# A change to a kernel

A Trainium2 kernel in raw Bass. Each change is traced through the code before it is run; then its result is given, and at the end why.

## The inputs

From the reference program:

~~~python
D_MODEL = 1024
BATCH = 1
SEQ = 256
DEPTH = 2
D_CONV_A = 512
CONV_A_WIDTH = 3
D_CONV_B = 512
CONV_B_WIDTH = 31
N_HEADS = 16
HEAD_DIM = 64
D_ATTN = N_HEADS * HEAD_DIM
BLOCK_Q = 128
N_GROUPS = 4
EXPERTS_PER_GROUP = 8
N_EXPERTS = N_GROUPS * EXPERTS_PER_GROUP
TOP_K = 2
D_EXPERT = 512
ROW_CHUNK = 256
LN_EPS = 1e-5
DEEPNORM_ALPHA = (2 * DEPTH) ** 0.25
DEEPNORM_BETA = (8 * DEPTH) ** -0.25
N_EVEN = (DEPTH + 1) // 2
N_ODD = DEPTH // 2
D_IN_EVEN = 3 * D_CONV_A + 2 * D_CONV_B
D_MIX_EVEN = D_CONV_A + D_CONV_B
RMS_EPS = 1e-6
ROPE_THETA = 500000.0
SSD_HEAD_DIM = 64
SSD_D_INNER = D_MODEL
SSD_HEADS = SSD_D_INNER // SSD_HEAD_DIM
SSD_GROUPS = 4
SSD_D_STATE = 128
SSD_CONV = 4
SSD_CHUNK = 256
SSD_CONV_DIM = SSD_D_INNER + 2 * SSD_GROUPS * SSD_D_STATE
DIL_PAIRS = ((128, 1), (512, 4), (2048, 16))
DIL_HEAD_DIM = 64
DIL_HEADS_PER_GROUP = 8
DIL_HEADS = DIL_HEADS_PER_GROUP * len(DIL_PAIRS)
DIL_QKV = DIL_HEADS * DIL_HEAD_DIM
MOBA_HEAD_DIM = 64
def setup_inputs(seed=0):
    out = dict(first_inputs(seed))
    for name, value in second_inputs(seed + 1).items():
        if name != "x":
            out[name + "_2"] = value
    return out
def setup_inputs(seed=0):
    import zlib
    import numpy as np
    out = dict(_drawn_inputs(seed))
    spreads = {}
    factors = {'even_conv_b_bias': 3.97,
     'even_norm_b_b': 7.411,
     'router_group_b': 8.0,
     'router_expert_b': 6.291,
     'even_conv_b_2': 6.188,
     'even_q_norm_2': 8.0,
     'even_k_norm_2': 8.0,
     'odd_norm_w_2': 5.751,
     'odd_q_norm_2': 8.0,
     'odd_k_norm_2': 8.0}
    for name, (base, spread) in spreads.items():
        noise = np.random.default_rng([zlib.crc32(name.encode()), seed]).standard_normal(out[name].shape)
        drawn = base * np.exp(spread * noise) if base else spread * noise
        out[name] = jnp.asarray(drawn.astype(out[name].dtype))
    for name, factor in factors.items():
        out[name] = (out[name] * factor).astype(out[name].dtype)
    return out
~~~

## The kernel

This version passes the check below. Parts that the changes do not touch are left out, as marked.

~~~python
from contextlib import ExitStack
import numpy as np
import concourse.bass as bass
from concourse import mybir
F32 = mybir.dt.float32
I32 = mybir.dt.int32
ALU = mybir.AluOpType
ACT = mybir.ActivationFunctionType
AX = mybir.AxisListType.X
P = 128
TOK = 256
D = 1024
KT = D // P
ALPHA = 4 ** 0.25
LN_EPS, RMS_EPS = 1e-5, 1e-6
# ... lines 16 to 18 left out
QUADS = EXPERTS // QUAD
# ... lines 20 to 22 left out
QUAD_CHUNKS = 3 * QUAD
# ... lines 24 to 28 left out
RING = 6
SLOT_WORDS = 4096
ARENA = 15800
STAGE_CHUNKS = [7, QUAD_CHUNKS * QUADS, 8, QUAD_CHUNKS * QUADS, 19, 10]
BASE = [sum(STAGE_CHUNKS[:n]) for n in range(len(STAGE_CHUNKS))]
CONV, MOE0, STICK, MOE1, SSD, MOBA = range(6)
TURNS = ["x0", "x1", "x2", "x3", "h4", "qk0", "y4", "qk1", "qk2", "h5", "qk3", "qk4"]
# ... lines 36 to 91 left out
def build(nc, a, out, first=0, last=5):
    on = range(first, last + 1)
    turns = [n for n in TURNS if int({"x": n[1:], "h": n[1:], "y": n[1:], "q": "4" if n in
             ("qk0", "qk1", "qk2") else "5"}[n[0]]) in on]
    turn = {n: k for k, n in enumerate(turns)}
    base, at = {}, 0
    for n in on:
        base[n] = at
        at += STAGE_CHUNKS[n]
    ctx = ExitStack()
    with ctx:
# ... lines 103 to 105 left out
        def sem(name):
            if name not in sems:
                sems[name] = ctx.enter_context(nc.semaphore(name))
            return sems[name]
# ... lines 110 to 112 left out
        x_w = sb("x_tok", 2 * D)
        xT_w = sb("xT", KT * TOK)
        ln_w = sb("ln_rows", 2 * D)
        arena = sb("arena", ARENA)
        ps = ctx.enter_context(nc.psum_tensor("ps", [P, 8, 512], F32))
# ... lines 118 to 123 left out
        class Region:
            def __init__(self, at=0, whole=None, size=ARENA):
                self.at, self.whole, self.size = at, arena if whole is None else whole, size
# ... lines 127 to 134 left out
        lnr = ln_w[:, :].rearrange("p (r c) -> p r c", r=2)
# ... lines 136 to 140 left out
        stats = sm(24, "p (t n s) -> p t n s", t=2, n=2)
        mv = sm(4, "p (t s) -> p t s", t=2)
        rstd = sm(2, "p (t s) -> p t s", t=2)
# ... lines 144 to 164 left out
        cnt_i = sb("cnt_i", 1, I32)
        root_w = sb("root_w", 3 * TOK)
        x_in = sem("x_in")
        const_in = sem("const_in")
        ln_in = sem("ln_in")
        w_in = [sem(f"w_in{s}") for s in range(RING)]
# ... lines 171 to 185 stand in the diff
            def add(self, ins):
                ins.then_inc(self.sem, 1)
                self.n += 1
            def settle(self):
                if self.n:
                    self.eng.wait_ge(self.sem, self.n)
            def settle_but(self, n):
                self.eng.wait_ge(self.sem, self.n - n)
            def run(self, ins):
                self.add(ins)
                self.settle()
# ... lines 197 to 214 left out
        yg = r(D)
# ... lines 216 to 218 left out
        sk_v = r(2 * D, "p (t c) -> p t c", t=2)
# ... lines 220 to 224 left out
        ss_z = r(2 * D, "p (t c) -> p t c", t=2)
        ss_pad = r(2 * 4 * (TOK + 3), "p (b m t) -> p b m t", b=2, m=4)
        ss_x = r(2 * D, "p (t c) -> p t c", t=2)
# ... lines 228 to 230 left out
        ss_y = r(2 * D, "p (t c) -> p t c", t=2)
# ... lines 232 to 236 left out
        def sq_words(n):
            at = 0 if n == 0 and SSD in on else 4096
            return arena[:, at:at + D]
        def rope_words(n):
            at = D + (0 if n == 0 and SSD in on else 4096)
            return arena[:, at:at + 512].rearrange("p (n t h j) -> p n t h j", n=4, t=2, h=8)
        r = Region(6144)
        at_qk = r(2 * D, "p (t c) -> p t c", t=2)
        r = Region(6144 + 2 * 4 * (TOK + 3))
        at_qkT = r(KT * TOK, "p (k t) -> p k t", k=KT)
        at_o_words = r(4 * D)
        at_oT = at_o_words[:, 0:3 * D].rearrange("p (g k t) -> p g k t", g=3, k=4)
        at_g4 = at_o_words[:, 3 * D:4 * D].rearrange("p (k t) -> p k t", k=4)
        at_g5 = at_o_words[:, 2 * D:4 * D].rearrange("p (k t) -> p k t", k=8)
        at_p = ln_w[:, 0:2 * HEAD_COLS].rearrange("p (h c) -> p h c", h=2)
# ... lines 252 to 258 stand in the diff
        head_v, head_y, head_w = (stat(32 * n, 32, g=2, t=2) for n in range(3))
        at_nmx = stat(96, 16, t=2)
        at_mx, at_den, at_wt = (stat(112 + 48 * n, 48, g=3, t=2) for n in range(3))
        at_em, at_ed = (stat(256 + 48 * n, 48, g=3, t=2) for n in range(2))
        at_lm, at_ls = stat(352, 16, t=2), stat(368, 16, t=2)
        def layer_no(stage):
            return sum(s in on for s in (MOE0, MOE1) if s <= stage)
        def g_no(n):
            return n if SSD in on else n - 3
        def taken(n):
            n = n if SSD in on else n + 3
            return (0, 3, 6, 10, 14)[n] - (0 if SSD in on else 10)
        def qk_turn(n):
            return f"qk{n if SSD in on else n + 3}"
# ... lines 273 to 278 left out
        out_v = out[0].rearrange("(t p) c -> p t c", p=P)
        def streamed(stage):
            if stage == CONV:
# ... lines 282 to 284 left out
            if stage == STICK:
                return [(8, cols(a["odd_w_qkv"][0], 512 * c)) for c in (0, 2, 4, 1, 3, 5)] + \
                    [(4, rows(a["odd_w_o"][0], c)) for c in range(2)]
            if stage == SSD:
# ... lines 289 to 298 left out
        def _(sp):
            sp.dma_start(x, a["x"][0].rearrange("(t p) c -> p t c", p=P)).then_inc(x_in, 16)
            def load(g, wide, src):
                if g >= RING:
                    sp.wait_ge(chunk_done, g - RING + 1)
                dst = (slot8 if wide == 8 else slot4)[g % RING]
                sp.dma_start(dst, src).then_inc(w_in[g % RING], 16)
# ... lines 306 to 309 left out
            def experts(stage, layer):
                b0 = base[stage]
                for j in range(QUAD_CHUNKS):
                    load(b0 + j, 4, expert_chunk(layer, 0, j))
                with sp.Fori(1, QUADS) as i:
                    for j in range(QUAD_CHUNKS):
                        g = b0 + j
                        sp.wait_ge(chunk_done, i * QUAD_CHUNKS + (g - RING + 1))
                        sp.dma_start(slot4[g % RING], expert_chunk(layer, i, j))\
                            .then_inc(w_in[g % RING], 16)
                sp.wait_ge(sem(f"m{layer}_counted"), 1)
                n = sp.value_load(cnt_i[0:1, :], min_val=0, max_val=TOK)
                more_chunk = sem(f"m{layer}_more_chunk")
                with sp.If(n > SLOTS):
                    sp.wait_ge(chunk_done, b0 + QUAD_CHUNKS * QUADS)
                    with sp.Fori(0, ROUNDS - 1) as rnd:
                        with sp.If(n - rnd * SLOTS > SLOTS):
                            with sp.Fori(0, QUADS) as i:
                                for j in range(QUAD_CHUNKS):
                                    if j % RING == 0:
                                        sp.wait_ge(more_chunk, rnd * (QUAD_CHUNKS * QUADS)
                                                   + i * QUAD_CHUNKS + (j + 1))
                                    sp.dma_start(slot4[(b0 + j) % RING], expert_chunk(layer, i, j))\
                                        .then_inc(sem(f"m{layer}_more_in"), 16)
                    sp.wait_ge(sem(f"m{layer}_more_over"), 1)
            for stage in on:
                if stage in (MOE0, MOE1):
                    experts(stage, stage // 2)
# ... lines 338 to 346 stand in the diff
            def rotate(grp, gains):
                mul = ALU.mult
                for w in range(2):
                    pool.wait_ge(sem("head_y"), 2 * grp + w + 1)
                    v, y, u = head_v[:, w], head_y[:, w], head_w[:, w]
                    step.run(pool.tensor_tensor(u, v, y, mul))
# ... lines 353 to 363 left out
                    step.settle()
# ... lines 365 to 367 left out
                    step.settle()
                    x1, x2 = qk[:, :, :, 0:8], qk[:, :, :, 8:16]
# ... lines 370 to 372 left out
                    for n, (a_, f) in enumerate(((x1, cos), (x2, sin), (x2, cos), (x1, sin))):
                        step.add(pool.tensor_tensor(part[:, n], a_, f, mul))
                    step.settle()
                    step.add(pool.tensor_tensor(x1, part[:, 0], part[:, 1], ALU.subtract))
                    step.add(pool.tensor_tensor(x2, part[:, 2], part[:, 3], ALU.add))
                    step.settle()
                    pool.sem_inc(sem("at_qk"), 1)
            pool.wait_ge(const_in, 32)
            for n, stage in enumerate(on):
# ... lines 382 to 388 stand in the diff
                if stage == CONV:
                    four, mul = [P, 4, TOK], ALU.mult
                    wa = Q("conv_a").rearrange("p (m k) -> p m k", k=CONV_A)
                    step.run(pool.memset(cv_apad[:, :, 0:CONV_A - 1], 0.0))
                    pool.wait_ge(sem("cv_a_out"), 2)
                    step.run(pool.tensor_tensor(cv_apad[:, :, CONV_A - 1:], cv_a[:, 0], cv_a[:, 1],
                                                mul))
                    for k in range(CONV_A):
                        tap = wa[:, :, k:k + 1].broadcast_to(four)
                        src = cv_apad[:, :, k:k + TOK]
                        step.run(pool.tensor_tensor(cv_a[:, 0] if k else cv_y, src, tap, mul))
# ... lines 400 to 402 left out
                    pool.tensor_tensor(cv_mixT[:, 0:4, :], cv_a[:, 2], cv_y, mul)\
                        .then_inc(sem("cv_ya"), 1)
                if stage == STICK:
                    for pr in range(SB_PAIRS):
                        sp = sk_sp[:, pr % 2]
                        pool.wait_ge(sem("sk_sp"), pr + 1)
# ... lines 409 to 414 stand in the diff
                    pool.wait_ge(sem("ss_y_taken"), 1)
                    for t in range(2):
                        pool.tensor_tensor(ss_y[:, t], ss_y[:, t], ss_z[:, t], ALU.mult)\
                            .then_inc(sem("ss_gated"), 1)
                    y4 = ss_y.rearrange("p t (q c) -> p (t q) c", q=4)
                    pool.wait_ge(sem("ss_rstd"), 1)
                    pool.tensor_tensor(y4, y4, ss_ss.unsqueeze(2).broadcast_to([P, 8, 256]),
                                       ALU.mult).then_inc(sem("ss_y"), 1)
                    rotate(1, gains)
                    rotate(2, gains)
                if stage == MOBA:
                    rotate(g_no(3), gains)
# ... lines 427 to 435 stand in the diff
                                           src[:, t, k * P:(k + 1) * P], ident)
                    ins.then_inc(transposed, 1)
            def wait_T(name):
                pe.wait_ge(moved_T, 4 * (turn[name] + 1))
            def channels(g, b0):
                arrive(pe, g)
# ... lines 442 to 447 left out
                ins.then_inc(chunk_done, 1)
            def tokens(g, b0):
# ... lines 450 to 455 left out
                ins.then_inc(chunk_done, 1)
            def residual(scale, tiles=(0, 1)):
                for t in tiles:
# ... lines 459 to 461 left out
            def output_tile(g0, n_chunks, mixT, scale, c, t):
# ... lines 463 to 466 left out
                w = slot4[(g0 + c) % RING]
                for n in range(2):
                    for k in range(4):
                        ins = pe.matmul(bank(2 * t + n), mixT[:, 4 * c + k, t * P:(t + 1) * P],
                                        w[:, k, n * 512:(n + 1) * 512], start=False,
                                        stop=(c == n_chunks - 1 and k == 3),
# ... lines 473 to 478 stand in the diff
                        before(c, t)
# ... lines 480 to 487 stand in the diff
                pe.wait_ge(sem("cv_sig"), 1)
                channels(g + 2, 4)
                pe.wait_ge(sem("cv_gated"), 1)
                channels(g + 3, 6)
                pe.wait_ge(sem("cv_a_out"), 1)
                channels(g + 4, 4)
# ... lines 494 to 509 left out
            def moe_round(tag, rnd, first_g, chunk, arrived):
                def s(name):
                    return sem(f"{tag}_{name}")
                def gather(half):
                    for k in range(4):
                        for t in range(2):
                            kk = 4 * half + k
                            ins = pe.matmul(ps[:, 6 + half, k * P:(k + 1) * P],
                                            x[:, t, kk * P:(kk + 1) * P],
# ... lines 519 to 525 left out
                with pe.Fori(0, QUADS) as i:
# ... lines 527 to 576 left out
                    pe.wait_ge(s("yg_moved"), i * 2 + (n2 * 2 + 2))
                    pe.wait_ge(s("back_moved"), i + (n2 + 1))
                    for t in range(2):
                        for n in range(2):
                            ins = pe.matmul(bank(2 * t + n), back[:, t * P:(t + 1) * P],
                                            yg[:, n * 512:(n + 1) * 512], start=False,
# ... lines 583 to 590 stand in the diff
                    for k in range(KT):
                        ins = pe.matmul(ps[:, 4, t * 36:(t + 1) * 36], xT[:, k, t * P:(t + 1) * P],
                                        rw[:, layer, k, :], start=(k == 0), stop=(k == KT - 1))
                ins.then_inc(sem("logits"), 1)
                residual(C("alpha"))
                pe.wait_ge(sem("chosen"), layer_no(stage))
# ... lines 597 to 602 left out
                b0 = base[stage]
                def arrived(eng, i, j):
                    g = b0 + j
                    eng.wait_ge(w_in[g % RING], i * (16 * QUAD_CHUNKS // RING)
                                + 16 * (g // RING + 1))
                moe_round(f"m{layer}", 0, b0, chunk_done, arrived)
                pe.wait_ge(sem(f"m{layer}_counted"), 1)
                n = pe.value_load(cnt_i[0:1, :], min_val=0, max_val=TOK)
                with pe.If(n > SLOTS):
                    pe.sem_inc(sem(f"m{layer}_more_chunk"), 1)
                    with pe.Fori(0, ROUNDS - 1) as rnd:
                        with pe.If(n - rnd * SLOTS > SLOTS):
                            def more(eng, i, j):
                                if j % RING == 0:
                                    eng.wait_ge(sem(f"m{layer}_more_in"),
                                                rnd * (16 * QUAD_CHUNKS * QUADS)
                                                + i * (16 * QUAD_CHUNKS) + 16 * (j + RING))
                            moe_round(f"m{layer}_more", rnd, b0, sem(f"m{layer}_more_chunk"), more)
# ... lines 621 to 628 stand in the diff
                pe.wait_ge(sem("sk_taken"), 1)
                tokens(g + 2, 4)
                units = [(c, part) for c in (3, 4, 5) for part in range(2)]
                def fill():
                    c, part = units.pop(0)
                    if part == 0:
# ... lines 635 to 647 left out
                    if part == 1:
                        ins.then_inc(chunk_done, 1)
# ... lines 650 to 714 left out
            def half(kind, g, part, b):
# ... lines 716 to 732 left out
                if part == 1:
                    ins.then_inc(chunk_done, 1)
# ... lines 735 to 743 left out
            def attention(grp, ahead, extra=None):
# ... lines 745 to 749 left out
                def fill():
                    if units:
                        half(*units.pop(0), 0)
                    elif extra:
                        extra.pop(0)()
                def scores(pr):
# ... lines 756 to 758 left out
                    for hh in range(2):
                        h = 2 * pr + hh
                        p0, b = 64 * hh, 2 + hh
                        q = at_qkT[p0:p0 + 64, h // 2, :]
                        k = at_qkT[p0:p0 + 64, 4 + h // 2, :]
# ... lines 764 to 797 left out
                    fill()
                    if pr:
                        mix(pr - 1)
                    turn_p(pr)
                fill()
                mix(3)
# ... lines 804 to 811 stand in the diff
                    for k in range(KT):
                        ins = pe.matmul(ps[:, 0, t * 16:(t + 1) * 16], xT[:, k, t * P:(t + 1) * P],
                                        dw[:, k, :], start=(k == 0), stop=(k == KT - 1))
                ins.then_inc(sem("ss_dt"), 1)
                for c in range(4):
                    if c >= 2:
# ... lines 818 to 883 left out
                def before(c, t):
# ... lines 885 to 889 left out
                        weights_T(1, 6)
                    elif (c, t) == (1, 1):
                        pe.wait_ge(sem("at_wT_used"), 1)
                        weights_T(2, 4)
                    elif (c, t) == (2, 0):
                        pe.wait_ge(sem("at_mixT"), 1)
# ... lines 896 to 903 stand in the diff
                        half(kind, g + n, part, 4 + 2 * (n % 2))
                no = 1 if SSD in on else 0
                attention(g_no(3), [(kind, g + 4 + n) for n, kind in enumerate("qkv")])
                def first_weights():
                    pe.wait_ge(sem("at_weighed"), no + 1)
                    pe.wait_ge(sem("at_proj"), projected[0])
# ... lines 910 to 920 left out
            run = {CONV: conv_mixers, MOE0: lambda: experts(MOE0, 0), STICK: stick_breaking,
                   MOE1: lambda: experts(MOE1, 1), SSD: ssd_dilated, MOBA: block_attention}
            for stage in on:
                run[stage]()
        @block.scalar
        def _(act):
# ... lines 927 to 935 stand in the diff
                act.wait_ge(chunk_done, g + 1)
            def root(n):
                roots[0] += 1
                act.wait_ge(sem("squares"), roots[0])
                y = root_w[:, TOK:TOK + n]
                step.run(act.activation(y, root_w[:, 0:n], ACT.Ln))
                act.activation(y, y, ACT.Exp, scale=-0.5).then_inc(sem("roots"), 1)
            def two_banks(b):
                return ps[:, b:b + 2, :]
            def conv_mixers():
                g = base[CONV]
                move_T("x0", xT)
                done(g)
                act.activation(cv_sig.rearrange("p (b c) -> p b c", b=2), two_banks(4),
                               ACT.Sigmoid).then_inc(sem("cv_sig"), 1)
                for c in range(3):
                    done(g + 2 + c)
                    act.activation(cv_a[:, c].rearrange("p (b m) t -> p b (m t)", b=2),
                                   two_banks(4 + 2 * (c % 2)), ACT.Copy)\
                        .then_inc(sem("cv_a_out"), 1)
                root(TOK)
                act.wait_ge(sem("cv_normed"), 1)
                for m in range(4):
# ... lines 959 to 965 stand in the diff
                n1, n2 = rnd * (QUADS + 1), rnd * QUADS
                def move_xg(count):
                    act.wait_ge(s("gathered"), count)
                    act.activation(xg[:, 4:8, :], ps[:, 7, :].rearrange("p (k s) -> p k s", k=4),
                                   ACT.Copy).then_inc(s("xg_moved"), 1)
                move_xg(n1 * 2 + 1)
# ... lines 972 to 988 left out
            def experts(stage, layer):
                move_T(f"x{stage}", xT)
                act.wait_ge(sem("shifted"), layer_no(stage))
                act.activation(ge, ge_m, ACT.Exp).then_inc(sem("g_exp"), 1)
                act.wait_ge(sem("gap"), layer_no(stage))
                act.activation(dexp[:, :, 0], gap, ACT.Exp).then_inc(sem("d_exp"), 1)
                moe_round(f"m{layer}", 0, chunk_done, base[stage])
# ... lines 996 to 1002 left out
                root(2)
            def stick_breaking():
                g = base[STICK]
                move_T("x2", xT)
                def take(c):
# ... lines 1008 to 1010 left out
                    if kind == 2:
                        ins = act.activation(sk_v[:, :, half * 512:(half + 1) * 512],
                                             two_banks(b), ACT.Copy)
                    else:
                        m = KT * kind + 4 * half
                        ins = act.activation(
                            sk_qk[:, m:m + 4].rearrange("p (b m) t -> p b (m t)", b=2),
                            two_banks(b), ACT.Copy, scale=1.0 if kind else 0.125)
# ... lines 1019 to 1029 left out
                for n in range(SB_PAIRS + 2):
# ... lines 1031 to 1039 left out
                        act.activation(sk_l[:, n % 2], sk_l[:, n % 2], ACT.Ln, bias=ones[:, 0:1])\
                            .then_inc(sem("sk_l"), 1)
                    if n + 1 < SB_PAIRS:
                        copy_z(n + 1)
                    if n in (0, 2, 4):
                        take(3 + n // 2)
                    if n >= 2:
# ... lines 1047 to 1053 stand in the diff
                    if grp or kind == "k":
                        act.wait_ge(sem("head_v"), 2 * grp + (kind == "k"))
                    act.activation(sq_words(grp).rearrange("p (t c) -> p t c", t=2), two_banks(b),
                                   ACT.Square).then_inc(sem("at_sq"), 1)
                    w = 512 * (kind == "k")
                    ins = act.activation(at_qk[:, :, w:w + 512], two_banks(b), ACT.Copy)
                elif kind == "v":
                    if grp:
                        act.wait_ge(sem("at_mixed"), 4 * grp)
                    ins = act.activation(at_v, two_banks(b), ACT.Copy)
                else:
                    ins = act.activation(gate_T(kind).rearrange("p (b m) t -> p b (m t)", b=2),
                                         two_banks(b), ACT.Silu)
# ... lines 1067 to 1075 left out
            def attention(grp, out_g, ahead, between=lambda pr: None):
                move_T(qk_turn(grp), at_qkT, 0.125)
# ... lines 1078 to 1108 left out
                move_pT(2)
                exps(3)
                if qk_ahead:
                    take(grp + 1, *ahead[1])
                move_pT(3)
                if qk_ahead:
# ... lines 1115 to 1122 stand in the diff
            def ssd_dilated():
                g = base[SSD]
                rms(SSD)
                act.wait_ge(sem("ss_dabs"), 1)
                step.run(act.activation(dt_v[2], dt_v[1], ACT.Exp, scale=-1.0))
                act.activation(dt_v[3], dt_v[2], ACT.Ln, bias=ones[:, 0:1])\
# ... lines 1129 to 1131 left out
                for c in range(4):
                    done(g + c)
                    for m in range(4):
                        src = ps[:, 4 + 2 * (c % 2) + m // 2, (m % 2) * TOK:(m % 2 + 1) * TOK]
# ... lines 1136 to 1138 left out
                        act.activation(ss_pad[:, c % 2, m, 3:3 + TOK], src, ACT.Copy)\
                            .then_inc(sem("ss_taken"), 1)
                        act.activation(xa[:, k, :], src, ACT.Identity, bias=b[:, k:k + 1],
# ... lines 1142 to 1145 left out
                for c in range(2):
                    done(g + 4 + c)
                    act.activation(ss_z[:, :, c * 512:(c + 1) * 512], two_banks(4 + 2 * c),
# ... lines 1149 to 1161 left out
                def between(pr):
# ... lines 1163 to 1171 left out
                    else:
                        root(8)
# ... lines 1174 to 1178 left out
            def block_attention():
                g = base[MOBA]
                rms(MOBA)
# ... lines 1182 to 1193 left out
            run = {CONV: conv_mixers, MOE0: lambda: experts(MOE0, 0), STICK: stick_breaking,
                   MOE1: lambda: experts(MOE1, 1), SSD: ssd_dilated, MOBA: block_attention}
            for stage in on:
                run[stage]()
        @block.vector
        def _(dve):
            step = Steps(dve, "dve_step")
            mul, add, sub, eq = ALU.mult, ALU.add, ALU.subtract, ALU.is_equal
# ... lines 1202 to 1208 stand in the diff
                    o = dst[:, 4 * kk:4 * kk + 4, (b // 2) * P:(b // 2 + 1) * P]
                    i = bank(b).rearrange("p (k c) -> p k c", k=4)
                    if column is None:
                        ins = dve.tensor_copy(o, i)
                    else:
                        f = column[:, 4 * kk:4 * kk + 4].unsqueeze(2).broadcast_to([P, 4, P])
                        ins = dve.tensor_tensor(o, i, f, mul)
                    ins.then_inc(moved_T, 1)
            def inv_root(o, i, scale, eps):
                n = int(np.prod(o.shape[1:]))
                dims = {2: "p (a) -> p a", 3: "p (a b) -> p a b"}[len(o.shape)]
                size = {} if len(o.shape) == 2 else {"b": o.shape[2]}
                v, y, w = (root_w[:, TOK * q:TOK * q + n].rearrange(dims, **size)
                           for q in range(3))
                dve.tensor_scalar(v, i, scale, eps, mul, add).then_inc(sem("squares"), 1)
                roots[0] += 1
                dve.wait_ge(sem("roots"), roots[0])
                step.run(dve.tensor_tensor(w, v, y, mul))
                step.run(dve.tensor_tensor(w, w, y, mul))
# ... lines 1228 to 1250 stand in the diff
                        if k:
                            step.settle_but(3)
                            ins = dve.scalar_tensor_tensor(
                                dst[:, m, :], src[:, m, k:k + TOK], w[:, m * n + k:m * n + k + 1],
                                dst[:, m, :], mul, add)
                        elif bias is not None:
                            ins = dve.tensor_scalar(dst[:, m, :], src[:, m, 0:TOK],
                                                    w[:, m * n:m * n + 1], bias[:, m:m + 1],
                                                    mul, add)
                        else:
                            ins = dve.tensor_scalar(dst[:, m, :], src[:, m, 0:TOK],
                                                    w[:, m * n:m * n + 1], None, mul)
                        step.add(ins)
            def conv_mixers():
                g = base[CONV]
                step.add(dve.memset(cv_gpad[:, :, 0:CONV_B - 1], 0.0))
                move_T("x0", xT)
                dve.wait_ge(chunk_done, g + 2)
                dve.wait_ge(sem("cv_sig"), 1)
                dve.tensor_tensor(cv_gpad[:, :, CONV_B - 1:],
                                  two_banks(6).rearrange("p b (m t) -> p (b m) t", m=2),
# ... lines 1272 to 1274 left out
                step.settle()
                taps(cv_gpad, cv_g, Q("conv_b"), CONV_B, Q("conv_bb"))
                step.settle()
                dve.sem_inc(sem("cv_convolved"), 1)
                dve.wait_ge(sem("cv_mean"), 1)
                step.run(dve.tensor_tensor(
                    cv_g, cv_g, ps[:, 6:7, 0:TOK].broadcast_to([P, 4, TOK]), sub))
                dve.tensor_tensor(cv_sq, cv_g, cv_g, mul).then_inc(sem("cv_squared"), 1)
                dve.wait_ge(sem("cv_var"), 1)
# ... lines 1284 to 1290 stand in the diff
                rv = rev.unsqueeze(1).broadcast_to([P, 2, n])
                step.run(dve.tensor_reduce(vmax, values, AX, ALU.max))
                step.run(dve.tensor_tensor(tie, values, vmax.unsqueeze(2).broadcast_to([P, 2, n]),
                                           eq))
                step.run(dve.tensor_tensor(tie, tie, rv, mul))
                step.run(dve.tensor_reduce(gidx, tie, AX, ALU.max))
# ... lines 1297 to 1328 left out
            def experts(stage, layer):
                no = layer_no(stage)
                move_T(f"x{stage}", xT)
# ... lines 1332 to 1337 left out
                dve.tensor_tensor(ge_m, lg[:, :, 0:4], gm.broadcast_to([P, 2, 4]), sub)\
# ... lines 1339 to 1346 left out
                dve.tensor_tensor(gap, top[:, 1, :, 0], top[:, 0, :, 0], sub)\
# ... lines 1348 to 1377 left out
                moe_round(f"m{layer}", 0, chunk_done, base[stage])
# ... lines 1379 to 1394 left out
            def stick_breaking():
                g = base[STICK]
                move_T("x2", xT)
# ... lines 1398 to 1411 left out
                def logs(pr):
# ... lines 1413 to 1416 left out
                    dve.tensor_tensor(w, sk_z[:, pr % 2], ps[:, 2:4, 0:HEAD_COLS], sub)\
# ... lines 1418 to 1421 left out
                        .then_inc(sem("sk_arg"), 1)
                magnitude(0)
                for n in range(SB_PAIRS + 1):
                    if n >= 1:
                        logs(n - 1)
                    if n < SB_PAIRS:
# ... lines 1428 to 1440 stand in the diff
                if grp:
                    dve.wait_ge(sem("at_qk"), 2 * (grp - 1) + w + 1)
                step.run(dve.tensor_reduce(head_w[:, w].rearrange("p t h -> p (t h)"),
                                           sq_words(grp).rearrange("p (h d) -> p h d", d=64),
                                           AX, add))
                dve.tensor_scalar(head_v[:, w], head_w[:, w], 1.0 / 64, RMS_EPS, mul, add)\
                    .then_inc(sem("head_v"), 1)
            def attention(grp, out_g, mask, qk_ahead, between=lambda: None, last=lambda: None):
                move_T(qk_turn(grp), at_qkT)
                def masked(pr):
# ... lines 1451 to 1462 left out
                    step.settle()
# ... lines 1464 to 1493 left out
            def ssd_dilated():
                g = base[SSD]
                rms_norm(1)
                move_T("h4", xT, range(4), Q("norm4"))
# ... lines 1498 to 1538 left out
                step.settle()
# ... lines 1540 to 1542 left out
                step.settle()
# ... lines 1544 to 1568 left out
                for t in range(2):
                    v = ss_y[:, t].rearrange("p (n c) -> p n c", n=2)
                    step.add(dve.tensor_tensor(v, two_banks(2 * t), v, add))
                step.settle()
                dve.sem_inc(sem("ss_y_taken"), 1)
                def between():
                    dve.wait_ge(sem("ss_sq"), 8)
                    inv_root(ss_ss, ss_ss, 1.0 / 256, RMS_EPS)
# ... lines 1577 to 1580 left out
                move_T("y4", mixT12, range(4), Q("ssd_norm"))
# ... lines 1582 to 1587 left out
                dve.tensor_tensor(em3, mx3, lm.unsqueeze(1).broadcast_to([P, 3, 16]), sub)\
# ... lines 1589 to 1596 left out
                for q in range(3):
                    o = at_oT[:, q].rearrange("p (b k) t -> p b (k t)", b=2)
                    dve.wait_ge(sem("at_wT"), q + 1)
                    dve.tensor_tensor(o, o, two_banks(6 if q == 1 else 4), mul)\
                        .then_inc(sem("at_wT_used"), 1)
                    dve.wait_ge(sem("at_wT_used"), q + 1)
                    if q:
                        step.run(dve.tensor_tensor(at_oT[:, 0], at_oT[:, 0], at_oT[:, q], add))
# ... lines 1605 to 1615 stand in the diff
                rms_norm(2 if two else 1)
                move_T("h5", xT, range(4), Q("norm5"))
                causal = C("att_add")[:, 3 * HEAD_COLS:]
                n, no = g_no(3), (1 if two else 0)
                mean_squares(n, "q")
                mean_squares(n, "k")
# ... lines 1622 to 1624 left out
                def mixed(grp):
# ... lines 1626 to 1629 left out
                    dve.tensor_tensor(o, o, two_banks(4 * grp), mul).then_inc(sem("at_wT_used"), 1)
                    dve.wait_ge(sem("at_wT_used"), wT)
                    dve.wait_ge(sem("at_proj"), (10 if two else 0) + 4 * (grp + 1))
                    dve.tensor_tensor(mixT12[:, 4 * grp:4 * grp + 4, :], at_oT[:, grp],
                                      at_g5[:, 4 * grp:4 * grp + 4], mul)\
                        .then_inc(sem("at_mixT"), 1)
# ... lines 1636 to 1642 stand in the diff
            if first != CONV:
                wait_x(dve, first)
            for stage in on:
                run[stage]()
INPUTS = ["x", "even_w_in", "even_w_out", "odd_w_qkv", "odd_w_o", "ln_mix_g", "ln_mix_b",
          "ln_ffn_g", "ln_ffn_b", "expert_w_up", "expert_w_down", "even_w_in_2", "even_w_out_2",
          "odd_w_in_2", "odd_w_out_2"]
def small_params(a):
# ... lines 1651 to 1653 left out
    def column(v):
# ... lines 1655 to 1659 left out
    put("conv_bb", column(a["even_conv_b_bias"][0]))
    put("norm_g", column(a["even_norm_b_g"][0]))
    put("norm_b", column(a["even_norm_b_b"][0]))
# ... lines 1663 to 1667 left out
    put("conv2_b", column(a["even_conv_b_2"][0]))
    put("norm4", column(a["even_norm_w_2"][0]))
    put("norm5", column(a["odd_norm_w_2"][0]))
    put("ssd_norm", column(a["even_ssd_norm_w_2"][0]))
# ... lines 1672 to 1677 left out
def kernel(**inputs):
# ... lines 1679 to 1687 left out
    out = nc.dram_tensor("out_x", (1, TOK, D), F32, kind="ExternalOutput").ap()
# ... lines 1689 to 1692 left out
~~~

## The check

Each version is built for the chip and then run in the instruction-level simulator with its race detector on. The run must end, and the outputs must be finite and agree with the reference within bounds. A version can fail by a data race, a semaphore race, a deadlock, NaN or inf, wrong values, a read of memory that it has not written, or a refusal by the build. The simulator fills memory that was never written with NaN and refuses most reads of bytes that still belong to an earlier tile.

## Change 1, to the kernel above

~~~diff
--- before.py
+++ after.py
@@ -171,15 +171,18 @@
         chunk_done = sem("chunk_done")
         transposed = sem("transposed")
         moved_T = sem("moved_T")
-        x_ready = sem("x_ready")
-        out_done = sem("out_done")
+        x_ready = [sem(f"x_ready{t}") for t in range(2)]
+        tile_out = sem("tile_out")
         def arrive(eng, g):
             eng.wait_ge(w_in[g % RING], 16 * (g // RING + 1))
-        def wait_x(eng, stage):
-            if stage == first:
-                eng.wait_ge(x_in, 16)
-            else:
-                eng.wait_ge(x_ready, stage - first)
+        def wait_x(eng, stage, tiles=(0, 1)):
+            for t in tiles:
+                if stage == first:
+                    eng.wait_ge(x_in, 16)
+                else:
+                    eng.wait_ge(x_ready[t], stage - first)
+        def out_no(stage):
+            return sum(n not in (MOE0, MOE1) for n in on if n <= stage)
         class Steps:
             def __init__(self, eng, name):
                 self.eng, self.sem, self.n = eng, sem(name), 0
@@ -252,7 +255,7 @@
         at_sm = ln_w[:, 2 * HEAD_COLS:4 * HEAD_COLS].rearrange("p (h c) -> p h c", h=2)
         at_stat = ln_w[:, 4 * HEAD_COLS:]
         at_h = at_qk
-        junk = lnr
+        junk = at_qkT.rearrange("p k t -> p (k t)").rearrange("p (t c) -> p t c", t=2)
         def stat(n0, n, **dims):
             return at_stat[:, n0:n0 + n].rearrange(
                 "p (g t h) -> p g t h" if "g" in dims else "p (t h) -> p t h", **dims)
@@ -338,9 +341,10 @@
                 else:
                     for n, (wide, src) in enumerate(streamed(stage)):
                         load(base[stage] + n, wide, src)
-            sp.wait_ge(x_ready, len(on))
-            sp.dma_start(out_v, x).then_inc(sem("out_stored"), 16)
-            sp.wait_ge(sem("out_stored"), 16)
+            for t in range(2):
+                sp.wait_ge(x_ready[t], len(on))
+                sp.dma_start(out_v[:, t, :], x[:, t, :]).then_inc(sem("out_stored"), 16)
+            sp.wait_ge(sem("out_stored"), 32)
         @block.gpsimd
         def _(pool):
             step = Steps(pool, "pool_step")
@@ -382,7 +386,8 @@
                 if stage <= MOE1:
                     kind = "ffn" if stage % 2 else "mix"
                     if n:
-                        pool.wait_ge(x_ready, n)
+                        for t in range(2):
+                            pool.wait_ge(x_ready[t], n)
                     for k, v in enumerate((a[f"ln_{kind}_g"], a[f"ln_{kind}_b"])):
                         pool.dma_start(lnr[:, k, :], v[stage // 2:stage // 2 + 1, :]
                                        .broadcast_to([P, D])).then_inc(ln_in, 16)
@@ -409,6 +414,12 @@
                         pool.tensor_tensor(sp, sp, C("stick_mul").unsqueeze(1)
                                            .broadcast_to([P, 2, HEAD_COLS]), ALU.mult)\
                             .then_inc(sem("sk_spm"), 1)
+                if stage in (MOE0, MOE1):
+                    pool.wait_ge(ln_in, 32 * (n + 1))
+                    pool.wait_ge(sem("normed"), layer_no(stage))
+                    step.run(pool.tensor_tensor(x[:, 0], x[:, 0], lnr[:, 0, :], ALU.mult))
+                    pool.tensor_tensor(x[:, 0], x[:, 0], lnr[:, 1, :], ALU.add)\
+                        .then_inc(x_ready[0], 1)
                 gains = Q("qk4") if stage == SSD else Q("qk5")
                 if stage == SSD:
                     rotate(0, gains)
@@ -427,9 +438,11 @@
                     rotate(g_no(4), gains)
         @block.tensor
         def _(pe):
-            def transposes(name, src):
+            def transposes(name, src, ready=lambda t: None):
                 for b in range(4):
                     t, kk = b // 2, b % 2
+                    if kk == 0:
+                        ready(t)
                     for j in range(4):
                         k = 4 * kk + j
                         ins = pe.transpose(bank(b)[:, j * P:(j + 1) * P],
@@ -473,6 +486,8 @@
                                         skip_group_check=True)
                 if t == 1:
                     ins.then_inc(chunk_done, 1)
+                elif c == n_chunks - 1:
+                    ins.then_inc(tile_out, 1)
             def output(g0, n_chunks, mixT, scale, first_chunk=0, before=lambda c, t: None):
                 for c in range(first_chunk, n_chunks):
                     for t in range(2):
@@ -480,8 +495,7 @@
                         output_tile(g0, n_chunks, mixT, scale, c, t)
             def conv_mixers():
                 g = base[CONV]
-                wait_x(pe, CONV)
-                transposes("x0", x)
+                transposes("x0", x, lambda t: wait_x(pe, CONV, (t,)))
                 wait_T("x0")
                 channels(g, 4)
                 channels(g + 1, 6)
@@ -583,8 +597,7 @@
                                             stop=False, skip_group_check=True)
                     ins.then_inc(s("scattered"), 1)
             def experts(stage, layer):
-                wait_x(pe, stage)
-                transposes(f"x{stage}", x)
+                transposes(f"x{stage}", x, lambda t: wait_x(pe, stage, (t,)))
                 wait_T(f"x{stage}")
                 rw = Q("router_w").rearrange("p (l k n) -> p l k n", l=2, k=KT)
                 for t in range(2):
@@ -621,8 +634,7 @@
                     pe.sem_inc(sem(f"m{layer}_more_over"), 1)
             def stick_breaking():
                 g = base[STICK]
-                wait_x(pe, STICK)
-                transposes("x2", x)
+                transposes("x2", x, lambda t: wait_x(pe, STICK, (t,)))
                 wait_T("x2")
                 channels(g, 4)
                 channels(g + 1, 6)
@@ -804,8 +816,7 @@
                 fill()
             def ssd_dilated():
                 g = base[SSD]
-                pe.wait_ge(sem("h_ready"), 1)
-                transposes("h4", at_h)
+                transposes("h4", at_h, lambda t: pe.wait_ge(sem(f"h_ready{t}"), 1))
                 wait_T("h4")
                 dw = Q("dt_w").rearrange("p (k n) -> p k n", k=KT)
                 for t in range(2):
@@ -896,8 +907,8 @@
                 output(g + 16, 3, mixT12, ident, before=before)
             def block_attention():
                 g = base[MOBA]
-                pe.wait_ge(sem("h_ready"), 2 if first <= SSD else 1)
-                transposes("h5", at_h)
+                transposes("h5", at_h,
+                           lambda t: pe.wait_ge(sem(f"h_ready{t}"), 2 if first <= SSD else 1))
                 wait_T("h5")
                 for n, kind in enumerate(("q", "k", "v", "gate")):
                     for part in range(2):
@@ -927,9 +938,10 @@
             step = Steps(act, "act_step")
             roots = [0]
             def move_T(name, dst, scale=1.0):
-                for b in (0, 2):
+                for b in (0, 2) if name[0] == "q" else (0, 1):
                     act.wait_ge(transposed, 4 * turn[name] + b + 1)
-                    act.activation(dst[:, 0:4, (b // 2) * P:(b // 2 + 1) * P],
+                    kk = b % 2
+                    act.activation(dst[:, 4 * kk:4 * kk + 4, (b // 2) * P:(b // 2 + 1) * P],
                                    bank(b).rearrange("p (k c) -> p k c", k=4), ACT.Copy,
                                    scale=scale).then_inc(moved_T, 1)
             def done(g):
@@ -959,7 +971,8 @@
                     act.activation(cv_mixT[:, 4 + m, :], cv_g[:, m, :], ACT.Silu,
                                    bias=Q("norm_b")[:, m:m + 1], scale=Q("norm_g")[:, m:m + 1])\
                         .then_inc(sem("cv_mixed"), 1)
-                root(2)
+                root(1)
+                root(1)
             def moe_round(tag, rnd, chunk, first_chunk):
                 def s(name):
                     return sem(f"{tag}_{name}")
@@ -1047,7 +1060,8 @@
                         act.wait_ge(sem("sk_o"), n - 1)
                         act.activation(sk_mixT[:, n - 2, :], ps[:, 4 + n % 2, 0:TOK], ACT.Copy)\
                             .then_inc(sem("sk_oT"), 1)
-                root(2)
+                root(1)
+                root(1)
             def take(grp, kind, g, b=0):
                 act.wait_ge(chunk_done, g + 1)
                 if kind in "qk":
@@ -1115,8 +1129,8 @@
                     head_root(grp + 1, "k")
                     take(grp + 1, *ahead[2])
             def rms(stage):
-                wait_x(act, stage)
                 for t in range(2):
+                    wait_x(act, stage, (t,))
                     act.activation(junk[:, t, :], x[:, t, :], ACT.Square,
                                    accum_out=mv[:, t, 0:1]).then_inc(sem("h_sq"), 1)
                 root(2)
@@ -1202,7 +1216,9 @@
             roots = [0]
             def two_banks(b):
                 return ps[:, b:b + 2, :]
-            def move_T(name, dst, banks=(1, 3), column=None):
+            def move_T(name, dst, banks=None, column=None):
+                if banks is None:
+                    banks = (1, 3) if name[0] == "q" else (2, 3)
                 for b in banks:
                     kk = b % 2
                     dve.wait_ge(transposed, 4 * turn[name] + b + 1)
@@ -1228,23 +1244,38 @@
                 step.run(dve.tensor_scalar(w, w, -0.5, 1.5, mul, add))
                 step.run(dve.tensor_tensor(o, y, w, mul))
             def layer_norm(stage):
-                for t in range(2):
+                split = stage in (CONV, STICK)
+                def statistics(t):
                     for n in range(2):
                         step.add(dve.bn_stats(stats[:, t, n, :], bank(2 * t + n)))
-                step.settle()
-                for t in range(2):
-                    step.add(dve.bn_aggr(mv[:, t, :], stats[:, t].rearrange("p n s -> p (n s)")))
-                step.settle()
-                inv_root(rstd[:, :, 0], mv[:, :, 1], 1.0, LN_EPS)
-                for t in range(2):
-                    step.add(dve.tensor_scalar(x[:, t].rearrange("p (n c) -> p n c", n=2),
-                                               two_banks(2 * t), mv[:, t, 0:1], rstd[:, t, 0:1],
-                                               sub, mul))
-                step.settle()
-                dve.wait_ge(ln_in, 32 * (stage - first + 1))
-                step.run(dve.tensor_tensor(x, x, lnr[:, 0:1, :].broadcast_to([P, 2, D]), mul))
-                dve.tensor_tensor(x, x, lnr[:, 1:2, :].broadcast_to([P, 2, D]), add)\
-                    .then_inc(x_ready, 1)
+                    step.settle()
+                    step.run(dve.bn_aggr(mv[:, t, :], stats[:, t].rearrange("p n s -> p (n s)")))
+                def scaled(t):
+                    return dve.tensor_scalar(x[:, t].rearrange("p (n c) -> p n c", n=2),
+                                             two_banks(2 * t), mv[:, t, 0:1], rstd[:, t, 0:1],
+                                             sub, mul)
+                def gained(t):
+                    dve.wait_ge(ln_in, 32 * (stage - first + 1))
+                    step.run(dve.tensor_tensor(x[:, t], x[:, t], lnr[:, 0, :], mul))
+                    dve.tensor_tensor(x[:, t], x[:, t], lnr[:, 1, :], add)\
+                        .then_inc(x_ready[t], 1)
+                if split:
+                    for t in range(2):
+                        if t == 0:
+                            dve.wait_ge(tile_out, out_no(stage))
+                        else:
+                            dve.wait_ge(chunk_done, base[stage] + STAGE_CHUNKS[stage])
+                        statistics(t)
+                        inv_root(rstd[:, t], mv[:, t, 1:2], 1.0, LN_EPS)
+                        step.run(scaled(t))
+                        gained(t)
+                else:
+                    statistics(0)
+                    statistics(1)
+                    inv_root(rstd[:, :, 0], mv[:, :, 1], 1.0, LN_EPS)
+                    scaled(0).then_inc(sem("normed"), 1)
+                    step.run(scaled(1))
+                    gained(1)
             def taps(src, dst, w, n, bias=None):
                 for k in range(n):
                     for m in range(4):
@@ -1284,7 +1315,6 @@
                 inv_root(cv_rstd, ps[:, 7, 0:TOK], 1.0, LN_EPS)
                 dve.tensor_tensor(cv_g, cv_g, cv_rstd.unsqueeze(1).broadcast_to([P, 4, TOK]), mul)\
                     .then_inc(sem("cv_normed"), 1)
-                dve.wait_ge(chunk_done, g + 7)
                 layer_norm(CONV)
             def first_max(values, n, rev, vmax, one):
                 tie = (tie4 if n == 4 else tie8)
@@ -1428,13 +1458,13 @@
                         soft(n)
                     if n + 1 < SB_PAIRS:
                         magnitude(n + 1)
-                dve.wait_ge(chunk_done, g + 8)
                 layer_norm(STICK)
             def rms_norm(no):
                 dve.wait_ge(sem("h_sq"), 2 * no)
                 inv_root(rstd[:, :, 0], mv[:, :, 0], 1.0 / D, RMS_EPS)
-                dve.tensor_tensor(at_h, x, rstd.broadcast_to([P, 2, D]), mul)\
-                    .then_inc(sem("h_ready"), 1)
+                for t in range(2):
+                    dve.tensor_scalar(at_h[:, t], x[:, t], rstd[:, t, 0:1], None, mul)\
+                        .then_inc(sem(f"h_ready{t}"), 1)
             def mean_squares(grp, kind):
                 w = int(kind == "k")
                 dve.wait_ge(sem("at_sq"), 2 * grp + w + 1)
@@ -1605,11 +1635,15 @@
                 dve.wait_ge(sem("at_proj"), 10)
                 dve.tensor_tensor(mixT12[:, 8:12, :], at_oT[:, 0], at_g4, mul)\
                     .then_inc(sem("at_mixT"), 1)
-                finish(g + 19)
-            def finish(chunks):
-                dve.wait_ge(chunk_done, chunks)
-                dve.tensor_copy(x.rearrange("p t (n c) -> p (t n) c", n=2), ps[:, 0:4, :])\
-                    .then_inc(x_ready, 1)
+                finish(SSD)
+            def finish(stage):
+                for t in range(2):
+                    if t == 0:
+                        dve.wait_ge(tile_out, out_no(stage))
+                    else:
+                        dve.wait_ge(chunk_done, base[stage] + STAGE_CHUNKS[stage])
+                    dve.tensor_copy(x[:, t].rearrange("p (n c) -> p n c", n=2),
+                                    two_banks(2 * t)).then_inc(x_ready[t], 1)
             def block_attention():
                 g = base[MOBA]
                 two = SSD in on
@@ -1636,7 +1670,7 @@
                 attention(n, 0, causal, True, last=lambda: reciprocals(0))
                 attention(n + 1, 1, causal, False, last=lambda: (mixed(0), reciprocals(1)))
                 mixed(1)
-                finish(g + 10)
+                finish(MOBA)
             dve.wait_ge(const_in, 32)
             run = {CONV: conv_mixers, MOE0: lambda: experts(MOE0, 0), STICK: stick_breaking,
                    MOE1: lambda: experts(MOE1, 1), SSD: ssd_dilated, MOBA: block_attention}
~~~

### Trace

1. Hunks in order.
- `x_ready` becomes two semaphores, `tile_out` is new, `wait_x` takes tiles, and `out_no` counts non-MoE stages.
- `junk` moves from `ln_w` to the words of `at_qkT`.
- SP stores x in two DMAs and waits for 32.
- Pool waits for both `x_ready` before reloading `lnr`. In MoE stages it applies gain and bias to `x[:, 0]`.
- PE `transposes` takes a per-tile `ready`. `output_tile` increments `tile_out` on the last chunk of tile 0. `h_ready` splits in two.
- ACT `move_T` takes banks 0 and 1 for names outside "q". `root(2)` becomes two `root(1)` in CONV and STICK. `rms` waits per tile.
- DVE `move_T` takes banks 2 and 3. `layer_norm`, `rms_norm` and `finish` work per tile.

2. Counts of `x_ready`. Over the six stages `x_ready[0]` is incremented by DVE (CONV), Pool (MOE0), DVE (STICK), Pool (MOE1), DVE (SSD), DVE (MOBA), which gives 6. `x_ready[1]` is incremented by DVE six times. SP waits for `len(on)` = 6 on each, and `wait_x(MOBA)` asks for 5. Can two engines' increments of `x_ready[0]` cross? Pool's second needs `normed`, which DVE issues after its first. DVE's third needs `tile_out` >= 2, and PE gets there only past `x_ready[0]` >= 2. They form a chain.

3. `tile_out`. `output_tile` with t == 0 and c == n_chunks - 1 occurs once per mixing stage, so the values are 1, 2, 3, 4. `out_no` gives CONV 1, STICK 2, SSD 3, MOBA 4. The printed `output` loop runs c outside and t inside, so tile 0 finishes banks 0 and 1 before (last, 1) writes banks 2 and 3. The Trainium skill (TensorE page) states that matmuls start and complete in program order, so the increment covers the earlier chunks of tile 0. The CONV and MOBA calls are partly left out; `stop` already depends on c being last.

4. Removed waits: `chunk_done, g + 7`, `g + 8` and `chunks`. The new tile-1 waits are BASE-like sums: CONV base + 7, STICK base + 8, SSD base + 19, MOBA base + 10. These are the same numbers. Tile 0 relies on `tile_out`. Do DVE reads of banks 0 and 1 meet PE writes? PE is then writing banks 2 and 3 only. After `x_ready[0]`, PE transposes tile 0 into banks 0 and 1 while DVE reads 2 and 3; tile 1's transposes wait for `x_ready[1]`. No bank is shared.

5. Transposes and moves. Bank b holds t = b // 2, kk = b % 2. ACT takes b = 0, 1, so dst 0:4 and 4:8 in columns 0:128. DVE takes b = 2, 3, so the same k ranges in columns 128:256. All four quarters are covered, with 4 increments of `moved_T`. "q" names keep (0, 2) and (1, 3). "h4", "h5" and "y4" on DVE pass `range(4)`. Can ACT overwrite `xT` while PE still reads it? ACT waits for `transposed`, incremented by PE after its earlier readers of `xT`.

6. Roots. CONV: DVE calls `inv_root(rstd[:, t], mv[:, t, 1:2], ...)`, shape [128, 1], n = 1, dims "p (a) -> p a". It uses words 0, 256 and 512 of `root_w`. ACT `root(1)` reads word 0 and writes word 256. Two calls meet two `root(1)`. In MoE `inv_root` on [P, 2] meets the remaining `root(2)`. The second call rewrites word 0 after `roots` was waited for, and ACT rewrites word 256 only after `squares`, which follows the settled reads. Each count matches.

7. MoE norm. DVE runs statistics of both tiles, then `scaled(0).then_inc(normed)`, `step.run(scaled(1))`, `gained(1)`. Pool waits for `ln_in` 32*(n+1) and `normed` 1 then 2, multiplies with `step.run`, then adds. All operands are SBUF, which GpSimd may access. Pool writes `x[:, 0]` and DVE `x[:, 1]`, disjoint words, and `lnr` is only read. Is the unsettled `scaled(0)` a hazard for later DVE writes of x, `rstd` or `mv`? Those come after PE work that waited for Pool's increment, itself after `normed`.

8. `lnr` reload. DMAs for stage n wait for both `x_ready` >= n, so Pool's own add and DVE's add of the previous stage are complete. In SSD the first writer of `ln_w` is the attention part (`head_w` from DVE), after `rms_norm` waited for `h_sq` = 2, which ACT reaches past both semaphores. Had `junk` stayed in `ln_w`, ACT's tile-0 square would have met the reads of `gained(1)`; that is why it moves.

9. New `junk`: `at_qkT` starts at 6144 + 2*4*259 = 8216 and holds 2048 words, to 10264. It takes shape [P, 2, 1024], inside the 15800-word arena. In SSD, ACT writes it after MOE1's `x_ready[0]`, which follows all expert work. In MOBA, tile 0's square can run while PE still does SSD's (2, 1) reading `mixT12`. Does `mixT12` overlap 8216..10264? Its definition is left out. Its first 2048 words receive y4 before turns qk1 and qk2, while `at_qk` (6144..8192) holds the next group, `at_qkT` is reused and `at_oT` (from 10264) accumulates. Past 14360 only 1440 words remain. If it is in the arena its first 2048 words therefore end by 6144, so all 3072 end by 7168, below 8216. Outside the arena there is no overlap. The readers of `at_qkT` are PE matmuls earlier than `tile_out`.

10. `mv` under `rms(SSD)`: ACT's accumulator writes `mv[:, 0, 0:1]` after Pool's increment, hence after `scaled(0)` read it. `scaled(1)` reads `mv[:, 1, 0:1]`, and ACT writes that word only after `x_ready[1]`. These are different words until then.

11. `rms_norm`: `tensor_scalar` with pointer scalar `rstd[:, t, 0:1]`, settled by the last `step.run` in `inv_root`. PE waits for `h_ready0` and `h_ready1` at 1, then 2. `at_h` is written only after both squares, so after SSD's `chunk_done`.

12. Writing `x[:, 0]` while PE still works on tile 1: PE's `residual(scale, tiles)` goes by tile and its body is left out; the tile-0 reads precede `tile_out`. `finish` copies [P, 2, 512] to [P, 2, 512].

13. Final store: two DMAs share `out_stored`, but the only wait is for the full 32, so no partial count is relied on. No cycle appears in Pool's new wait either: `normed` depends on DVE and PE, not on later Pool work.

14. Weighing: no printed line yields a fault. The riskiest new access is ACT's `junk` write for MOBA tile 0 during PE's last tile. It is closed by `elif c == n_chunks - 1: ins.then_inc(tile_out, 1)` together with the placement of `mixT12` deduced in step 9. The forecast is a pass, with some doubt left for unseen lines.

Verdict before the run: it passes the check (chance of passing: 86 in 100).

### Result

The version passed the check.

## Why change 1 passed

A near version failed with a data race:

~~~text
RaceCondition: Single-core race (core 0)
WRITE(ln_rows) without proper synchronization with prior op READ(ln_rows) which is DVE instruction #453, but this WRITE is only synchronized with DVE instructions through #451.
Prior Instruction I-6309 : DVE TensorTensor wait:S[ln_in]>=128 out=[dt.float32@x_tok_set+1024:[[2048, 128], [1, 1024]]] in=[dt.float32@x_tok_set+1024:[[2048, 128], [1, 1024]], dt.float32@ln_rows_set:[[2048, 128], [1, 1024]]] op=AluOpType.mult  update:S[dve_step]++1
[cut]
~~~

From that version to this one:

~~~diff
--- before.py
+++ after.py
@@ -256,5 +256,5 @@
         at_stat = ln_w[:, 4 * HEAD_COLS:]
         at_h = at_qk
-        junk = lnr
+        junk = at_qkT.rearrange("p k t -> p (k t)").rearrange("p (t c) -> p t c", t=2)
         def stat(n0, n, **dims):
             return at_stat[:, n0:n0 + n].rearrange(
~~~

The easiest place to break was ACT's scratch output in `rms(SSD)`. After MOE1, tile 0 of x is finished by Pool, whose `x_ready[0]` increment rests on DVE only through `scaled(0).then_inc(sem("normed"), 1)`. ACT then passes `wait_x(act, stage, (t,))` for t = 0 and squares into `junk[:, 0, :]`, while DVE may still be in `scaled(1)` or `gained(1)`.

With `junk = lnr`, that square writes the gain row that `gained(1)` reads. The message fits: the read waits for `ln_in` >= 128 = 32 * 4 (MOE1), works on `x_tok_set+1024` (tile 1) and reads the first 1024 words of `ln_rows_set`. It is DVE #453, with order known only through #451. The writer is cut from the message, but the one line that differs moves only ACT's square, so the writer is that square. #451 is likely `scaled(0)`.

Before the change, the single `x_ready` increment sat on DVE's last add over both tiles, so `junk = lnr` was safe.

Now `junk` is `at_qkT`, arena words 8216 to 10264, which `gained(1)` never touches. The rule, from the code and the message: a wait orders only what precedes its increment. The race is real by the code's ordering; a chip was not run.

The trace in hindsight. The forecast was right. Step 8 decided it: "ACT's tile-0 square would have met the reads of `gained(1)`", which the near version's message bears out. One reason in step 7 is false for SSD: the next DVE write of `rstd`, in `rms_norm`, follows no PE work that waited for Pool's increment; it follows `h_sq`, which ACT raises after waiting for both `x_ready`. The order it claimed still holds by that route. Recounted: six increments on each `x_ready`, `tile_out` up to 4, 6144 + 2072 = 8216, and 15800 - 14360 = 1440. Step 9 placed `mixT12` by inference from a left-out definition, and steps 3 and 12 leaned on left-out output calls and the body of `residual`; the pass settles these doubts for the simulator only.

To carry over. When one completion semaphore is split by tile and another engine takes over a tile, list every buffer that later consumers write after the early signal, scratch outputs included, and check that the slower tile's work no longer reads it.
